# A change to a kernel

A Trainium2 kernel in Tile for eight cores. Each change is traced through the code before it is run; then its result is given, and at the end why.

## The inputs

From the reference program:

~~~python
D_MODEL = 1024
BATCH = 1
SEQ = 256
DEPTH = 2
N_MIXERS = 2
HEAD_DIM = 64
N_MIX_HEADS = 12
W_MIX = N_MIX_HEADS * HEAD_DIM
N_MEM_HEADS = 4
W_MEM = N_MEM_HEADS * HEAD_DIM
N_MEM = 256
GMLP_CHUNK = 128
MOBA_BLOCK = 256
MOBA_TOPK = 3
MOBA_Q_BLOCK = 64
D_FF = int(math.ceil(8 * D_MODEL / 3 / 256) * 256)
ALPHA = (2.0 * DEPTH) ** 0.25
BETA = (8.0 * DEPTH) ** -0.25
LN_EPS = 1e-5
kernel_name = "hybrid_gmlp_moba_memxattn_deepnorm"
_drawn_inputs = setup_float32
def setup_float32(seed: int = 0) -> dict:
    key = jax.random.key(0)
    ks = jax.random.split(key, 16)
    n_a = (DEPTH + 1) // 2
    n_b = DEPTH // 2
    D = D_MODEL
    nrm = jax.random.normal
    f32 = jnp.float32
    return {
        "x": nrm(ks[0], (BATCH, SEQ, D), f32),
        "mem": nrm(ks[1], (BATCH, N_MEM, D), f32),
        "a_w_in": nrm(ks[2], (n_a, D, 2 * W_MIX + W_MEM), f32) * D ** -0.5,
        "a_ln_v_g": 1.0 + 0.02 * nrm(ks[3], (n_a, W_MIX), f32),
        "a_ln_v_b": 0.02 * nrm(ks[4], (n_a, W_MIX), f32),
        "a_w_s": nrm(ks[5], (n_a, N_MIX_HEADS, GMLP_CHUNK, GMLP_CHUNK), f32) * GMLP_CHUNK ** -0.5,
        "a_b_s": 1.0 + 0.1 * nrm(ks[6], (n_a, N_MIX_HEADS, GMLP_CHUNK), f32),
        "b_w_in": nrm(ks[7], (n_b, D, 3 * W_MIX + W_MEM), f32) * D ** -0.5,
        "w_mem_kv": nrm(ks[8], (DEPTH, D, 2 * W_MEM), f32) * D ** -0.5,
        "w_mix_out": nrm(ks[9], (DEPTH, W_MIX + W_MEM, D), f32) * (W_MIX + W_MEM) ** -0.5 * BETA,
        "ln_mix_g": 1.0 + 0.02 * nrm(ks[10], (DEPTH, D), f32),
        "ln_mix_b": 0.02 * nrm(ks[11], (DEPTH, D), f32),
        "w_ffn_in": nrm(ks[12], (DEPTH, D, 2 * D_FF), f32) * D ** -0.5,
        "w_ffn_out": nrm(ks[13], (DEPTH, D_FF, D), f32) * D_FF ** -0.5 * BETA,
        "ln_ffn_g": 1.0 + 0.02 * nrm(ks[14], (DEPTH, D), f32),
        "ln_ffn_b": 0.02 * nrm(ks[15], (DEPTH, D), f32),
    }
def setup_float32(seed=0):
    import zlib
    import numpy as np
    out = dict(_drawn_inputs(seed))
    spreads = {}
    factors = {'a_ln_v_g': 99.127, 'a_ln_v_b': 97.308, 'a_b_s': 9.893, 'mem': 3.043, 'w_mem_kv': 2.908}
    for name, (base, spread) in spreads.items():
        noise = np.random.default_rng([zlib.crc32(name.encode()), seed]).standard_normal(out[name].shape)
        drawn = base * np.exp(spread * noise) if base else spread * noise
        out[name] = __import__('jax').numpy.asarray(drawn.astype(out[name].dtype))
    for name, factor in factors.items():
        out[name] = (out[name] * factor).astype(out[name].dtype)
    return out
def setup_inputs():
    return {k: jnp.asarray(v).astype(jnp.bfloat16) for k, v in setup_float32(0).items()}
~~~

## The kernel

This version passes the check below.

~~~python
import concourse.bass as bass
from concourse import mybir
BF = mybir.dt.bfloat16
HF = mybir.dt.float16
F32 = mybir.dt.float32
I32 = mybir.dt.int32
AF = mybir.ActivationFunctionType
OP = mybir.AluOpType
AX = mybir.AxisListType
D = 1024
KT = 8
W_MIX = 768
D_FF = 2816
FF = 352
ALPHA = 4.0 ** 0.25
EPS = 1e-5
BIG = -1.0e30
FT = [(0, 128), (128, 128), (256, 96)]
def input_shard_spec():
    return {"w_ffn_out": (None, ("core_a", "core_b", "hbm"), None)}
ENG = mybir.EngineType
ORDER = """
tA:2 tB tA vA pad:2 tB w_pr:2 vA tB vA w_pr:2 w_fg0 wfA:5 vB:3 w_fg0 vA:2 tM0:2 vB w_fg0 tM1 vA vB w_fg0 w_mo0 w_fu0 vB w_fu0 tM1 vs q cg q km cg sg
w_fu0 km mv pad sg m1 mv m1 m0 w_fu0 lp:2 cg w_fo1:2 m1 u m0 m1 sg u m1 m0 u:2 w_fo1 wfA m0 cg wfA:4 cg sg u w_fg1 cg g1:2 w_fg1 m1:2 m0:4 g0:3 m0:2
wfA:4 g0 g1 w_fg1:2 m1:2 c0 g0:2 c0 m1 g1:2 wfA:2 lA0 w_fo0:2 xA0 g1 lA0 c0 lA0 wfB lA0:4 ms lA0 wfB:3 lB0 fA0 lA0:2 c0 w_fo0 w_fu1:4 xB0 lA0 fA0:2
lB0:5 w_b:3 lA0:5 fA0:4 lB0:5 w_b lB0:4 fA0:5 fB0:3 lB0 fA0:2 fB0:2 w_b fB0 w_b fB0:2 fA0:14 fB0:10 w_b w_mk:2 w_mo1 fA0:2 c1 fB0:9 lA1 c1:2 lA1:2 c1
wfB cb fB0:2 xA1 fB0 cb lA1 wfB mk lA1:2 cb lA1 mw cb lA1:5 mk aA:2 mw lA1:4 aA:8 lB1 xB1 aA wfA aA:2 wfA:2 aA:2 wfA:2 aA:3 lB1:3 aA lB1 aA:3 lB1 aA:2
lB1 aA lB1 aA lB1:5 aB:2 aA lB1:2 aB:5 lB1 aB:15 aA:4 aB aA wfA:12 aA:2 wfA:5 aA:3 aB:6 wfA:8 aB:2 wfA:6 lA2 aB:2 xA2 aB lA2 wfB:5 aB lA2:2 aB:2 lA2:3
fA1:3 lB2 lA2:7 fA1 xB2 fA1 lA2:2 lB2:8 fA1:3 lB2 fA1:6 lB2:4 fB1:4 lB2:2 fB1:2 fA1:4 fB1:2 fA1:7 fB1:3 fA1:3 fB1:7 fA1:2 fB1:12 lA3:4 wfB:12 lB3
lA3:2 lB3:3 lA3:7 lB3:2 lA3:3 wfA:7 lA3:2 lB3:12 lA3 lB3
"""
class Recorder:
    def __init__(self, eng, box):
        self.eng, self.box = eng, box
    def __getattr__(self, name):
        f = getattr(self.eng, name)
        def call(*a, **k):
            r = f(*a, **k)
            if hasattr(r, "ins"):
                self.box[0] = r
            return r
        return call
def advance(g, n):
    for _ in range(n):
        if next(g, StopIteration) is StopIteration:
            return
def drain(g):
    for _ in g:
        pass
def kernel(tc, ins, outs):
    nc = tc.nc
    with tc.sbuf_pool(name="const", bufs=1) as cp, tc.sbuf_pool(name="wts", bufs=1) as wp, \
            tc.sbuf_pool(name="act", bufs=1) as ap, tc.sbuf_pool(name="tmp", bufs=2) as tp, \
            tc.psum_pool(name="psA", bufs=4) as pA, tc.psum_pool(name="psO", bufs=2) as pO, \
            tc.psum_pool(name="psY", bufs=1) as pY, \
            tc.manual_schedule(engines={ENG.PE, ENG.DVE, ENG.Activation, ENG.Pool, ENG.SP}):
        body(tc, nc, ins, outs[0], cp, wp, ap, tp, pA, pO, pY)
def body(tc, nc, ins, out, cp, wp, ap, tp, pA, pO, pY):
    groups = [list(range(8))]
    box = [None]
    sp, act, V, g = nc.sync, Recorder(nc.scalar, box), Recorder(nc.vector, box), nc.gpsimd
    mm = Recorder(nc.tensor, box).matmul
    def wk(ap_):
        return ap_.rearrange("(k p) c -> p k c", p=128)
    def copy_act(o, i, scale=1.0):
        return act.activation(o, i, AF.Copy, scale=scale)
    def bankA(dt=F32, cols=512):
        return pA.tile([128, cols], dt, name="a")
    ybank = [pY.tile([128, 512], F32, name=f"y{h}") for h in range(2)]
    xT = ap.tile([128, KT, 256], BF, name="xT")
    memT = ap.tile([128, KT, 256], BF, name="memT")
    xP = ap.tile([128, 2, D], BF, name="xP")
    memP = ap.tile([128, 2, D], BF, name="memP")
    sp.dma_start(out=xP[:, 0, :], in_=ins["x"][0][0:128, :])
    sp.dma_start(out=xP[:, 1, :], in_=ins["x"][0][128:256, :])
    pq = nc.scalar.partition_id()
    hq = pq // 2
    idn = cp.tile([128, 128], BF, name="idn")
    idh = cp.tile([128, 128], HF, name="idh")
    onesf = cp.tile([128, 128], BF, name="ones")
    onesm = cp.tile([128, 128], BF, name="onesm")
    mskQ = cp.tile([128, 128], BF, name="mskQ")
    mskK = cp.tile([128, 128], BF, name="mskK")
    tril = cp.tile([128, 128], BF, name="tril")
    sel = cp.tile([128, 16], BF, name="sel")
    V.memset(onesf[:], 1.0)
    V.memset(onesm[:], 1.0 / D)
    V.memset(mskQ[:], 0.0)
    V.memset(mskK[:], 0.0)
    g.affine_select(out=idn[:], in_=onesf[:], compare_op=OP.is_equal, fill=0.0, base=0, pattern=[[-1, 128]], channel_multiplier=1)
    g.affine_select(out=tril[:], in_=onesf[:], compare_op=OP.is_ge, fill=0.0, base=0, pattern=[[1, 128]], channel_multiplier=-1)
    pid = sp.partition_id()
    hp = pid // 2
    a_in = wk(ins["a_w_in"][0])
    b_in = wk(ins["b_w_in"][0])
    Wv0 = wp.tile([128, KT, 96], BF, name="Wv0")
    Wu0 = wp.tile([128, KT, 96], BF, name="Wu0")
    Wq0 = wp.tile([128, KT, 64], BF, name="Wq0")
    Wkm = [wp.tile([128, KT, 64], BF, name=f"Wkm{l}") for l in range(2)]
    Wvm = [wp.tile([128, KT, 32], BF, name=f"Wvm{l}") for l in range(2)]
    ws = wp.tile([128, 2, 128], BF, name="ws")
    bs = wp.tile([128, 2, 128], BF, name="bs")
    lvg = wp.tile([128, 96], BF, name="lvg")
    lvbB = wp.tile([128, 96], BF, name="lvbB")
    prow = wp.tile([128, 128], BF, name="prow")
    V.memset(bs[:], 0.0)
    V.memset(lvg[:], 0.0)
    V.memset(prow[64:128, :], 0.0)
    Wmo = [wp.tile([128, D], BF, name=f"Wmo{l}") for l in range(2)]
    Wg = [wp.tile([128, KT, FF], BF, name=f"Wfg{l}") for l in range(2)]
    Wu = [wp.tile([128, KT, FF], BF, name=f"Wfu{l}") for l in range(2)]
    Wo = [wp.tile([128, 3, D], BF, name=f"Wo{l}") for l in range(2)]
    W1 = wp.tile([128, KT, 480], BF, name="W1")
    Wq1, Wk1, Wv1, Wqm1 = W1[:, :, 0:128], W1[:, :, 128:256], W1[:, :, 256:352], W1[:, :, 352:480]
    wkv = [wk(ins["w_mem_kv"][l]) for l in range(2)]
    nc.scalar.dma_start(out=Wv0[:, :, 0:64], in_=a_in[:, :, bass.ds(pq * 64 + 768, 64)])
    nc.scalar.dma_start(out=Wv0[:, :, 64:96], in_=a_in[:, :, bass.ds(pq * 32 + 1280, 32)])
    nc.scalar.dma_start(out=Wq0[:], in_=a_in[:, :, bass.ds(hq * 64 + 1536, 64)])
    nc.scalar.dma_start(out=Wkm[0][:], in_=wkv[0][:, :, bass.ds(hq * 64, 64)])
    for h in range(2):
        sp.dma_start(out=memP[:, h, :], in_=ins["mem"][0][h * 128:h * 128 + 128, :])
    sp.dma_start(out=Wu0[:, :, 0:64], in_=a_in[:, :, bass.ds(pid * 64, 64)])
    sp.dma_start(out=Wu0[:, :, 64:96], in_=a_in[:, :, bass.ds(pid * 32 + 512, 32)])
    sp.dma_start(out=Wvm[0][:], in_=wkv[0][:, :, bass.ds(pid * 32 + 256, 32)])
    def load_mo(l):
        w = ins["w_mix_out"][l]
        return [sp.dma_start(out=Wmo[l][0:64, :], in_=w[bass.ds(pid * 64, 64), :]),
                sp.dma_start(out=Wmo[l][64:96, :], in_=w[bass.ds(pid * 32 + 512, 32), :]),
                sp.dma_start(out=Wmo[l][96:128, :], in_=w[bass.ds(pid * 32 + 768, 32), :])]
    def load_fi(l, k0):
        w = wk(ins["w_ffn_in"][l])
        return [sp.dma_start(out=Wg[l][:, k0:k0 + 4, :], in_=w[:, k0:k0 + 4, bass.ds(pid * FF, FF)]),
                sp.dma_start(out=Wu[l][:, k0:k0 + 4, :], in_=w[:, k0:k0 + 4, bass.ds(pid * FF + D_FF, FF)])]
    def load_fo(l):
        w2 = ins["w_ffn_out"][l]
        return [sp.dma_start(out=Wo[l][0:rn, i, :], in_=w2[r0:r0 + rn, :]) for i, (r0, rn) in enumerate(FT)]
    def ld(dst, src):
        return [sp.dma_start(out=dst, in_=src)]
    fi = [wk(ins["w_ffn_in"][l]) for l in range(2)]
    def fg(l, k0):
        return ld(Wg[l][:, k0:k0 + 2, :], fi[l][:, k0:k0 + 2, bass.ds(pid * FF, FF)])
    def fu(l, k0):
        return ld(Wu[l][:, k0:k0 + 2, :], fi[l][:, k0:k0 + 2, bass.ds(pid * FF + D_FF, FF)])
    def fo(l, i):
        r0, rn = FT[i]
        return ld(Wo[l][0:rn, i, :], ins["w_ffn_out"][l][r0:r0 + rn, :])
    def bw(dst, c0, n):
        return ld(dst, b_in[:, :, bass.ds(c0, n)])
    later = dict(
        pr=[lambda i=i, nm=nm: ld(prow[16 * i:16 * i + 16, :], ins[nm].rearrange("l (k p) -> (l k) p", p=128))
            for i, nm in enumerate(["ln_mix_g", "ln_mix_b", "ln_ffn_g", "ln_ffn_b"])],
        mo0=[lambda: load_mo(0)],
        fg0=[lambda k=k: fg(0, k) for k in (0, 2, 4, 6)],
        fu0=[lambda k=k: fu(0, k) for k in (0, 2, 4, 6)],
        fo0=[lambda i=i: fo(0, i) for i in range(3)],
        b=[lambda: bw(Wq1[:, :, 0:64], pid * 64, 64),
           lambda: bw(Wq1[:, :, 64:128], hp * 64 + 512, 64),
           lambda: bw(Wqm1[:, :, 64:128], hp * 64 + 2304, 64),
           lambda: bw(Wk1[:, :, 0:64], pid * 64 + 768, 64),
           lambda: bw(Wk1[:, :, 64:128], hp * 64 + 1280, 64),
           lambda: bw(Wv1[:, :, 0:64], pid * 64 + 1536, 64),
           lambda: bw(Wv1[:, :, 64:96], pid * 32 + 2048, 32)],
        mk=[lambda: ld(Wkm[1][:], wkv[1][:, :, bass.ds(hp * 64, 64)]),
            lambda: ld(Wvm[1][:], wkv[1][:, :, bass.ds(pid * 32 + 256, 32)])],
        mo1=[lambda: load_mo(1)],
        fg1=[lambda k=k: fg(1, k) for k in (0, 2, 4, 6)],
        fu1=[lambda k=k: fu(1, k) for k in (0, 2, 4, 6)],
        fo1=[lambda i=i: fo(1, i) for i in range(3)])
    def weights_gen(group):
        for f in later[group]:
            for d in f():
                tc.add_manual_dep(d.ins, box[0].ins.name, mybir.DependencyInfo(mybir.DependencyClass.Sync, mybir.DependencyReason.DATA), reason="weights in the order of their use")
            yield
    Vx = ap.tile([128, 2, 4, 33], BF, name="Vx")
    Vmx = ap.tile([128, 2, 2, 33], BF, name="Vmx")
    V.memset(Vx[:], 1.0)
    V.memset(Vmx[:], 1.0)
    nc.scalar.preload_act_table_set("exp_and_others")
    V.tensor_copy(idh[:], idn[:])
    with nc.allow_low_precision("0/1 selector"):
        V.tensor_reduce(out=sel[:], in_=idn[:].rearrange("p (r q) -> p q r", r=8), axis=AX.X, op=OP.add)
    prm = cp.tile([128, 4, 2, 8], F32, name="prm")
    gbt = cp.tile([128, 2, 2, 8, 2], HF, name="gbt")
    gsc = cp.tile([128, 4, 2, 8], F32, name="gsc")
    st_own = ap.tile([128, 2, 2], F32, name="st_own")
    st_all = ap.tile([128, 8, 2, 2], F32, name="st_all")
    NST = 4
    pb = [[ap.tile([128, D], BF, name=f"pb{s}{h}") for h in range(2)] for s in range(NST)]
    rc = [[ap.tile([128, D], BF, name=f"rc{s}{h}") for h in range(2)] for s in range(NST)]
    xs = [[ap.tile([128, 8, 16], HF, name=f"xs{s}{h}") for h in range(2)] for s in range(NST)]
    xg = [[ap.tile([128, 8, 8, 16], HF, name=f"xg{s}{h}") for h in range(2)] for s in range(NST - 1)]
    fin = [ap.tile([128, D], BF, name=f"fin{h}") for h in range(2)]
    xa = [[ap.tile([128, 8, 16], HF, name=f"xa{s}{h}") for h in range(2)] for s in range(NST)]
    Dsel = cp.tile([128, 2, 8], F32, name="Dsel")
    cgb = cp.tile([128, 2], F32, name="cgb")
    V.tensor_reduce(out=Dsel[:], in_=idn[:, 0:64].rearrange("p (a l k) -> p l k a", a=4, l=2), axis=AX.X, op=OP.add)
    V.tensor_reduce(out=cgb[:], in_=idn[:, 0:64].rearrange("p (t i q) -> p i t q", t=2, i=2), axis=AX.XY, op=OP.add)
    V.tensor_scalar(out=cgb[:, 0:1], in0=cgb[:, 0:1], scalar1=-0.375 * ALPHA, scalar2=None, op0=OP.mult)
    V.tensor_scalar(out=cgb[:, 1:2], in0=cgb[:, 1:2], scalar1=ALPHA, scalar2=None, op0=OP.mult)
    mrow = [[ap.tile([128, 8, 16], HF, name=f"mrow{s}{h}") for h in range(2)] for s in range(NST)]
    for r in mrow[1:]:
        for t in r:
            V.memset(t[:], 0.0)
    sto = [[ap.tile([128, 24], F32, name=f"sto{s}{h}") for h in range(2)] for s in range(NST - 1)]
    sta = [[ap.tile([128, 8, 24], F32, name=f"sta{s}{h}") for h in range(2)] for s in range(NST - 1)]
    for r in sto:
        for t in r:
            V.memset(t[:], 0.0)
    shared = [st_all[:], fin[0][:], fin[1][:]] + [t[:] for l in (rc, xg, sta) for r in l for t in r]
    with tc.collective(replica_groups=groups, shared_outs=shared, sems=2 + 5 * NST - 2 + NST - 1 + 1) as cc:
        sems = list(cc.sems)
        pa = g.partition_id()
        ha = pa // 2
        g.dma_start(out=ws[:, 0, :], in_=ins["a_w_s"][0][bass.ds(pa, 1)].rearrange("g t s -> (g t) s"))
        g.dma_start(out=ws[:, 1, :], in_=ins["a_w_s"][0][bass.ds(ha + 8, 1)].rearrange("g t s -> (g t) s"))
        g.dma_start(out=bs[0:1, 0, :], in_=ins["a_b_s"][0][bass.ds(pa, 1), :])
        g.dma_start(out=bs[0:1, 1, :], in_=ins["a_b_s"][0][bass.ds(ha + 8, 1), :])
        for t, nm, p in ((lvg, "a_ln_v_g", 1), (lvbB, "a_ln_v_b", 128)):
            for c0, n, off in ((0, 64, pa * 64), (64, 32, pa * 32 + 512)):
                g.dma_start(out=t[0:p, c0:c0 + n], in_=ins[nm][:, bass.ds(off, n)].to_broadcast([p, n]))
        def gather(dst, src, pat, rearr=False):
            s = sems.pop(0)
            kw = dict(rearrange=pat) if rearr else dict(repeat=pat)
            inc = cc.remote_dma_broadcast_einops(dst, src, remote_sem=s, **kw)
            cc.wait_inc(s, inc, acquire=[dst])
        def rsqrt_gen(v, shape, tag, res, dst=None, V=V):
            y0 = tp.tile(shape, I32, name="y0" + tag)
            V.tensor_scalar(out=y0[:], in0=v.bitcast(I32), scalar1=-0.5, scalar2=float(0x5F3759DF), op0=OP.mult, op1=OP.add)
            yield
            yf = y0[:].bitcast(F32)
            t = tp.tile(shape, F32, name="t" + tag)
            V.tensor_tensor(out=t[:], in0=v, in1=yf, op=OP.mult)
            yield
            w = tp.tile(shape, F32, name="w" + tag)
            V.tensor_tensor(out=w[:], in0=t[:], in1=yf, op=OP.mult)
            yield
            q = tp.tile(shape, F32, name="q" + tag)
            V.scalar_tensor_tensor(out=q[:], in0=w[:], scalar=-10.0 / 3.0, in1=w[:], op0=OP.add, op1=OP.mult)
            yield
            if dst is None:
                dst = tp.tile(shape, F32, name="r" + tag)[:]
            V.scalar_tensor_tensor(out=dst, in0=q[:], scalar=5.0, in1=yf, op0=OP.add, op1=OP.mult)
            res.append(dst)
            yield
        def evac_gen(s, h, o, scale):
            dst = pb[s][h]
            V.tensor_scalar(out=dst[:, 0:512], in0=o[0][:], scalar1=scale, scalar2=None, op0=OP.mult)
            yield
            e = copy_act(dst[:, 512:1024], o[1][:], scale)
            gather(rc[s][h][:], dst[:], "R (S p) f -> S (R p) f", rearr=True)
            yield
        def mix_out(l, h, mixT):
            o = [pO.tile([128, 512], F32, name="o") for _ in range(2)]
            for n in range(2):
                mm(o[n][:], mixT[:], Wmo[l][:, n * 512:n * 512 + 512], start=True, stop=True)
            return o
        def ln_gen(s, h, typ, l):
            last = s + 1 == NST
            gi = gsc[:, typ, l, :].unsqueeze(2).to_broadcast([128, 8, 16])
            y = ybank[h][:, 0:128].rearrange("p (k t) -> p k t", k=8)
            st = ybank[h][:, 128:160].rearrange("p (a t) -> p a t", a=2)
            mm(y, idn[:], xa[s][h][:], start=True, stop=False)
            if s:
                mm(y, prow[:], mrow[s][h][:], start=False, stop=False)
            for k in range(KT):
                mm(y[:, k, :], rc[s][h][:, k * 128:k * 128 + 128], sel[:], start=False, stop=(k == KT - 1))
            yield
            yb = tp.tile([128, 8, 2, 16], BF, name="yb")
            copy_act(yb[:, :, 0, :], y)
            yield
            act.activation(yb[:, :, 1, :], y, AF.Square)
            yield
            for k in range(KT):
                mm(st, onesm[:], yb[:, k, :, :], start=(k == 0), stop=(k == KT - 1))
            yield
            msq = tp.tile([128, 16], F32, name="msq")
            act.activation(msq[:], st[:, 0, :], AF.Square)
            yield
            if last:
                me = tp.tile([128, 16], F32, name="me")
                copy_act(me[:], st[:, 0, :])
            else:
                copy_act(sto[s][h][0:1, 16:24].bitcast(HF), st[0:1, 0, :])
            yield
            v = tp.tile([128, 16], F32, name="v")
            V.scalar_tensor_tensor(out=v[:], in0=st[:, 1, :], scalar=EPS, in1=msq[:], op0=OP.add, op1=OP.subtract)
            yield
            if last:
                d = tp.tile([128, 8, 16], F32, name="d")
                V.tensor_tensor(out=d[:], in0=y, in1=me[:].unsqueeze(1).to_broadcast([128, 8, 16]), op=OP.subtract)
                yield
                dg = tp.tile([128, 8, 16], F32, name="dgl")
                V.tensor_tensor(out=dg[:], in0=d[:], in1=gi, op=OP.mult)
                yield
            res = []
            r = tp.tile([128, 16], F32, name="rr")[:] if last else sto[s][h][:, 0:16]
            yield from rsqrt_gen(v[:], [128, 16], "l", res, r)
            rb = r.unsqueeze(1).to_broadcast([128, 8, 16])
            if last:
                z = tp.tile([128, 8, 16], F32, name="z")
                V.tensor_tensor(out=z[:], in0=dg[:], in1=rb, op=OP.mult)
                yield
                V.tensor_tensor(out=xs[s][h][:], in0=z[:], in1=prm[:, typ + 1, l, :].unsqueeze(2).to_broadcast([128, 8, 16]), op=OP.add)
                yield
                pt = bankA(HF, D)
                for k in range(KT):
                    nc.tensor.transpose(pt[0:16, k * 128:k * 128 + 128], xs[s][h][:, k, :], idh[:])
                yield
                ot = ap.tile([16, D], BF, name=f"ot{h}")
                copy_act(ot[:, 0:512], pt[0:16, 0:512])
                yield
                V.tensor_copy(ot[:, 512:1024], pt[0:16, 512:1024])
                gather(fin[h][:], ot[:], "R t f -> S (R t) f")
                sp.dma_start(out=out[0, h * 128:h * 128 + 128, :], in_=fin[h][:])
            else:
                V.scalar_tensor_tensor(out=sto[s][h][32:33, 16:24].bitcast(HF), in0=v[32:33, :], scalar=0.140625, in1=r[32:33, :], op0=OP.mult, op1=OP.mult)
                gather(sta[s][h][:], sto[s][h][:], "R p f -> S p R f")
                yield
                V.scalar_tensor_tensor(out=xa[s + 1][h][:], in0=xs[s][h][:], scalar=ALPHA, in1=rb, op0=OP.mult, op1=OP.mult)
                yield
                p0 = 16 * typ
                mr = tp.tile([128, 16], F32, name="mr")
                V.scalar_tensor_tensor(out=mr[p0:p0 + 32, :], in0=st[p0:p0 + 32, 0, :], scalar=cgb[p0:p0 + 32, 0:1], in1=r[p0:p0 + 32, :], op0=OP.mult, op1=OP.mult)
                yield
                V.scalar_tensor_tensor(out=mrow[s + 1][h][p0:p0 + 32], in0=mr[p0:p0 + 32, :].unsqueeze(1).to_broadcast([32, 8, 16]), scalar=cgb[p0:p0 + 32, 1:2], in1=Dsel[p0:p0 + 32, l, :].unsqueeze(2).to_broadcast([32, 8, 16]), op0=OP.add, op1=OP.mult)
            yield
        def xs_gen(s, h, typ, l):
            y = ybank[h][:, 0:128].rearrange("p (k t) -> p k t", k=8)
            V.tensor_tensor(out=xs[s][h][:], in0=y, in1=gsc[:, typ, l, :].unsqueeze(2).to_broadcast([128, 8, 16]), op=OP.mult)
            gather(xg[s][h][:], xs[s][h][:], "R p k t -> S p R k t")
            yield
        def r_of(s, h):
            return sta[s][h][:, :, 0:16]
        def ms_of(s, h):
            return sta[s][h][:, :, 16:24].bitcast(HF)
        def r_col(s, h, c, tag):
            jk = tp.tile([128, 8, 16], F32, name="jr")
            o = tp.tile([128, 1], F32, name="rc" + tag)
            V.scalar_tensor_tensor(out=jk[:], in0=idn[:].rearrange("p (r t) -> p r t", r=8), scalar=c, in1=r_of(s, h), op0=OP.mult, op1=OP.mult, accum_out=o[:])
            return o
        def neg_max_diag(sap, tag):
            m = tp.tile([128, 1], F32, name="m" + tag)
            V.tensor_reduce(out=m[:], in_=sap, axis=AX.X, op=OP.max, negate=True)
            yield
            dg = tp.tile([128, 128], BF, name="dg" + tag)
            V.tensor_scalar(out=dg[:], in0=idn[:], scalar1=m[:], scalar2=None, op0=OP.mult)
            return dg
        gv = [ap.tile([128, 96], F32, name=f"gv{h}") for h in range(2)]
        def fill_gen(h):
            while True:
                mm(ybank[h][:, 320:448], onesf[:], onesm[:], start=True, stop=True)
                yield
        filler = [fill_gen(h) for h in range(2)]
        advance(filler[0], 22)
        pv = nc.vector.partition_id()
        def tr_gen(dst, src, h):
            pt = bankA(BF, D)
            for k in range(KT):
                nc.tensor.transpose(pt[:, k * 128:k * 128 + 128], src[:, h, k * 128:k * 128 + 128], idn[:])
            yield
            dv, pv_ = dst[:, :, h * 128:h * 128 + 128], pt[:].rearrange("p (k t) -> p k t", k=8)
            V.tensor_copy(dv, pv_)
            yield
            if dst is xT:
                V.tensor_scalar(out=xa[0][h][:], in0=xT[:, :, bass.ds(pv * 16 + h * 128, 16)], scalar1=ALPHA, scalar2=None, op0=OP.mult)
                yield
        def v_gen(h):
            ps = bankA()
            v = ps[:, 0:96]
            for k in range(KT):
                mm(v, xT[:, k, h * 128:h * 128 + 128], Wv0[:, k, :], start=(k == 0), stop=(k == KT - 1))
            yield
            jk = tp.tile([128, 96], F32, name="jk")
            yield from gelu2(gv[h][:], v, [128, 96], "v", st_own[:, h, 0:1])
            yield
            act.activation(jk[:], gv[h][:], AF.Square, accum_out=st_own[:, h, 1:2])
            yield
        def vs_gen():
            gather(st_all[:], st_own[:], "R p h f -> S p R h f")
            yield
        def gelu2(dst, u, shape, tag, acc=None):
            uq = tp.tile(shape, F32, name="uq" + tag)
            act.activation(uq[:], u, AF.Square)
            yield
            ui = tp.tile(shape, F32, name="ui" + tag)
            V.scalar_tensor_tensor(out=ui[:], in0=uq[:], scalar=1.0 / 0.044715, in1=u, op0=OP.add, op1=OP.mult)
            yield
            ut = tp.tile(shape, F32, name="ut" + tag)
            act.activation(ut[:], ui[:], AF.Tanh, scale=0.044715 * 0.7978845608028654)
            yield
            kw = {} if acc is None else dict(accum_out=acc)
            V.scalar_tensor_tensor(out=dst, in0=ut[:], scalar=1.0, in1=u, op0=OP.add, op1=OP.mult, **kw)
        def mask_gen():
            g.affine_select(out=mskQ[:], in_=mskQ[:], compare_op=OP.is_ge, fill=BIG, base=0, pattern=[[-1, 128]], channel_multiplier=1)
            g.affine_select(out=mskK[:], in_=mskK[:], compare_op=OP.is_ge, fill=BIG, base=0, pattern=[[1, 128]], channel_multiplier=-1)
            yield
        KmT = [ap.tile([128, 256], HF, name=f"KmT{l}") for l in range(2)]
        V.memset(KmT[0][64:128, :], 0.0)
        def memk_gen(l):
            ps = bankA()
            p0 = 64 * l
            for k in range(KT):
                mm(ps[p0:p0 + 64, 0:256], Wkm[l][:, k, :], memT[:, k, :], start=(k == 0), stop=(k == KT - 1))
            yield
            V.tensor_copy(KmT[l][p0:p0 + 64, :], ps[p0:p0 + 64, 0:256])
            yield
        def memv_gen(l):
            ps = bankA()
            for j in range(2):
                for k in range(KT):
                    mm(ps[:, j * 32:j * 32 + 32], memT[:, k, j * 128:j * 128 + 128], Wvm[l][:, k, :], start=(k == 0), stop=(k == KT - 1))
            yield
            V.tensor_copy(Vmx[:, l, :, 0:32], ps[:, 0:64].rearrange("p (a b) -> p a b", a=2))
            yield
        qT0 = ap.tile([128, 256], HF, name="qT0")
        V.memset(qT0[64:128, :], 0.0)
        def q_gen():
            ps = bankA()
            for k in range(KT):
                mm(ps[0:64, 0:256], Wq0[:, k, :], xT[:, k, :], start=(k == 0), stop=(k == KT - 1))
            yield
            V.tensor_copy(qT0[0:64, :], ps[0:64, 0:256])
            yield
        mixT = [[ap.tile([128, 128], BF, name=f"mixT{l}{h}") for h in range(2)] for l in range(2)]
        def mem_gen(h):
            sq = bankA()
            mm(sq[:, 0:256], qT0[:, h * 128:h * 128 + 128], KmT[0][:], start=True, stop=True)
            yield
            dg = yield from neg_max_diag(sq[:, 0:256], "m")
            yield
            sk = bankA()
            for j in range(2):
                mm(sk[:, j * 128:j * 128 + 128], KmT[0][:, j * 128:j * 128 + 128], qT0[:, h * 128:h * 128 + 128], start=(j == 0), stop=False)
            mm(sk[:, 0:256].rearrange("p (j t) -> p j t", j=2), onesf[:], dg[:].unsqueeze(1).to_broadcast([128, 2, 128]), start=False, stop=True)
            yield
            PT = tp.tile([128, 2, 128], BF, name="PTm")
            act.activation(PT[:].rearrange("p a b -> p (a b)"), sk[:, 0:256], AF.Exp, scale=0.125)
            yield
            po = bankA()
            for j in range(2):
                mm(po[:, 0:33], PT[:, j, :], Vmx[:, 0, j, :], start=(j == 0), stop=(j == 1))
            yield
            rcp = tp.tile([128, 1], F32, name="rcpm")
            V.reciprocal(rcp[:], po[:, 32:33])
            yield
            mq = tp.tile([128, 32], BF, name="mqm")
            V.tensor_scalar(out=mq[:], in0=po[:, 0:32], scalar1=rcp[:], scalar2=None, op0=OP.mult)
            yield
            mm(po[96:128, 128:256], mq[:], idn[:], start=True, stop=True)
            yield
            copy_act(mixT[0][h][96:128, :], po[96:128, 128:256])
            yield
        wT = cp.tile([128, 2, 128], BF, name="wT")
        Cg = cp.tile([96, 128], F32, name="Cg")
        gcol = cp.tile([96, 1], F32, name="gcol")
        def const_gen():
            for i in range(2):
                pt = bankA(BF, 1024)
                nc.tensor.transpose(pt[:, 0:128], ws[:, i, :], idn[:])
                yield
                V.tensor_tensor(out=wT[:, i, :], in0=pt[:, 0:128], in1=tril[:], op=OP.mult)
                yield
            psc = bankA()
            for (r0, rn, i) in ((0, 64, 0), (64, 32, 1)):
                mm(psc[r0:r0 + rn, 0:128], lvbB[:, r0:r0 + rn], wT[:, i, :], start=True, stop=False)
                mm(psc[r0:r0 + rn, 0:128], onesf[:, 0:rn], bs[:, i, :], start=False, stop=True)
            mm(psc[0:96, 128:129], lvg[:], onesf[:, 0:1], start=True, stop=True)
            yield
            V.tensor_scalar(out=Cg[:], in0=psc[0:96, 0:128], scalar1=0.5, scalar2=None, op0=OP.mult)
            V.tensor_scalar(out=gcol[:], in0=psc[0:96, 128:129], scalar1=0.5, scalar2=None, op0=OP.mult)
            yield
        uT = ap.tile([96, 256], BF, name="uT")
        def u_gen():
            ps = bankA()
            u = ps[0:96, 0:256]
            for k in range(KT):
                mm(u, Wu0[:, k, :], xT[:, k, :], start=(k == 0), stop=(k == KT - 1))
            yield
            yield from gelu2(uT[:], u, [96, 256], "u")
            yield
        zz = [ap.tile([128, 96], BF, name=f"zv{h}") for h in range(2)]
        def stats_gen():
            def tl(name, dt=F32):
                return tp.tile([128, 2], dt, name=name)
            def ts(o, i, a, b, op0, op1):
                g.tensor_scalar(out=o, in0=i, scalar1=a, scalar2=b, op0=op0, op1=op1)
            def tt(o, a, b, op):
                g.tensor_tensor(out=o, in0=a, in1=b, op=op)
            mean = tp.tile([128, 2, 2], F32, name="mean")
            V.tensor_reduce(out=mean[:], in_=st_all[:].rearrange("p r h f -> p h f r"), axis=AX.X, op=OP.add)
            yield
            mv, e2, m2, vv, tv, wv, w3, qv, q5, rv = (tl(n) for n in ("mv", "e2", "m2", "vv", "tv", "wv", "w3", "qv", "q5", "rv"))
            y0 = tl("y0v", I32)
            yf = y0[:].bitcast(F32)
            ts(mv[:], mean[:, :, 0], 1.0 / W_MIX, None, OP.mult, OP.bypass)
            ts(e2[:], mean[:, :, 1], 1.0 / W_MIX, EPS * 4.0, OP.mult, OP.add)
            tt(m2[:], mv[:], mv[:], OP.mult)
            tt(vv[:], e2[:], m2[:], OP.subtract)
            ts(y0[:], vv[:].bitcast(I32), -0.5, float(0x5F3759DF), OP.mult, OP.add)
            tt(tv[:], vv[:], yf, OP.mult)
            tt(wv[:], tv[:], yf, OP.mult)
            ts(w3[:], wv[:], -10.0 / 3.0, None, OP.add, OP.bypass)
            tt(qv[:], w3[:], wv[:], OP.mult)
            ts(q5[:], qv[:], 5.0, 0.375, OP.add, OP.mult)
            tt(rv[:], q5[:], yf, OP.mult)
            yield
            for h in range(2):
                V.tensor_scalar(out=zz[h][:], in0=gv[h][:], scalar1=mv[:, h:h + 1], scalar2=rv[:, h:h + 1], op0=OP.subtract, op1=OP.mult)
                yield
        def gate_gen(h):
            sv = bankA()
            mm(sv[0:64, 0:128], zz[h][:, 0:64], wT[:, 0, :], start=True, stop=True)
            mm(sv[64:96, 0:128], zz[h][:, 64:96], wT[:, 1, :], start=True, stop=True)
            yield
            gt = tp.tile([96, 128], F32, name="gt")
            V.scalar_tensor_tensor(out=gt[:], in0=sv[0:96, 0:128], scalar=gcol[:], in1=Cg[:], op0=OP.mult, op1=OP.add)
            yield
            V.tensor_tensor(out=mixT[0][h][0:96, :], in0=gt[:], in1=uT[:, h * 128:h * 128 + 128], op=OP.mult)
            yield
            o = mix_out(0, h, mixT[0][h])
            yield
            yield from evac_gen(0, h, o, 1.0)
        def lp_gen():
            pt = bankA(BF, 1024)
            nc.tensor.transpose(pt[:, 0:128], prow[:], idn[:])
            yield
            V.tensor_copy(prm[:].rearrange("p a b c -> p (a b c)"), pt[:, 0:64])
            V.tensor_scalar(out=gsc[:], in0=prm[:], scalar1=0.375, scalar2=None, op0=OP.mult)
            for i in range(2):
                V.tensor_scalar(out=gbt[:, i, :, :, 0], in0=prm[:, 2 * i], scalar1=-0.375, scalar2=None, op0=OP.mult)
                V.tensor_copy(gbt[:, i, :, :, 1], prm[:, 2 * i + 1])
            yield
        crow = [cp.tile([128, 2 * FF], HF, name=f"crow{l}") for l in range(2)]
        crb = cp.tile([128, 480], HF, name="crb")
        for c_ in crow:
            V.memset(c_[:], 0.0)
        def pad_gen():
            def zero(t, n):
                act.activation(t, onesf[:, 0:1].to_broadcast([128, n]), AF.Copy, scale=0.0)
            zero(crb[:], 480)
            yield
            zero(qz[:].rearrange("p h i t -> p (h i t)"), 512)
            yield
            act.activation(KmT[1][0:64, :], onesf[0:64, 0:1].to_broadcast([64, 256]), AF.Copy, scale=0.0)
            act.activation(Wqm1[:, :, 0:64], onesf[:, 0:64].unsqueeze(1).to_broadcast([128, KT, 64]), AF.Copy, scale=0.0)
            yield
        qz = cp.tile([128, 2, 2, 128], HF, name="qz")
        def rows_of(parts, gb, dst, tag):
            ps = bankA()
            for i, (W, c0, r0) in enumerate(parts):
                for k in range(KT):
                    mm(ps[:, 2 * i:2 * i + 2], W[:, k, c0:c0 + 128], gb[:, k, :], start=(i == 0 and k == 0), stop=(i + 1 == len(parts) and k == KT - 1))
            yield
            n = len(parts)
            cc = cp.tile([128, n, 64], HF, name="cc" + tag)
            V.memset(cc[:], 0.0)
            V.tensor_copy(cc[:].rearrange("p i (a b) -> p i a b", b=32)[:, :, :, 0], ps[:, 0:2 * n].rearrange("p (i c) -> p i c", c=2))
            yield
            pr = bankA(HF, D)
            for i, (W, c0, r0) in enumerate(parts):
                nc.tensor.transpose(pr[0:64, r0:r0 + 128], cc[:, i, :], idh[:])
            yield
            w = parts[-1][2] + 128
            copy_act(dst[0:64, 0:w], pr[0:64, 0:w])
            yield
        def crow_gen(l):
            return rows_of([(W, c0, j * FF + c0) for j, W in enumerate((Wg[l], Wu[l])) for c0 in (0, 128, FF - 128)], gbt[:, 0, l], crow[l], f"f{l}")
        def crb_gen():
            return rows_of([(W1, c0, c0) for c0 in (0, 128, 224, 352)], gbt[:, 1, 0], crb, "b")
        def ffn_gen(l, h):
            s = 2 * l
            src = xg[s][h]
            ms, r = ms_of(s, h), r_of(s, h)
            hT = tp.tile([128, 3, 128], BF, name="hT")
            G, U = bankA(), bankA()
            for ps, W in ((G, Wg[l]), (U, Wu[l])):
                for i, (c0, cn) in enumerate(FT):
                    for k in range(KT):
                        mm(ps[0:cn, i * 128:i * 128 + 128], W[:, k, c0:c0 + cn], src[:, :, k, :], start=(i == 0 and k == 0), stop=False)
                    yield
            for j, ps in ((1, U), (0, G)):
                for i in (2, 0, 1):
                    c0, cn = FT[i]
                    mm(ps[0:cn, i * 128:i * 128 + 128], crow[l][:, j * FF + c0:j * FF + c0 + cn], ms, start=False, stop=(i == 1))
                yield
            t1 = tp.tile([128, 3, 128], F32, name="t1")
            th = tp.tile([128, 3, 128], F32, name="th")
            gu = tp.tile([128, 3, 128], F32, name="gu")
            us = tp.tile([128, 3, 128], F32, name="us")
            def ps_(t, i):
                return t[0:FT[i][1], i * 128:i * 128 + 128]
            def f_us(i):
                copy_act(us[0:FT[i][1], i, :], ps_(U, i))
            def f_th(i):
                act.activation(th[0:FT[i][1], i, :], t1[0:FT[i][1], i, :], AF.Tanh, scale=0.5)
            def f_t1(i):
                n = FT[i][1]
                V.tensor_tensor(out=t1[0:n, i, :].rearrange("p (r t) -> p r t", r=8), in0=ps_(G, i).rearrange("p (r t) -> p r t", r=8), in1=r[0:n], op=OP.mult)
            def f_gu(i):
                n = FT[i][1]
                V.tensor_tensor(out=gu[0:n, i, :], in0=ps_(G, i), in1=us[0:n, i, :], op=OP.mult)
            def f_h(i):
                n = FT[i][1]
                V.scalar_tensor_tensor(out=hT[0:n, i, :], in0=th[0:n, i, :], scalar=1.0, in1=gu[0:n, i, :], op0=OP.add, op1=OP.mult)
            o = [pO.tile([128, 512], F32, name="o") for _ in range(2)]
            def f_o(i):
                c0, cn = FT[i]
                for n in range(2):
                    mm(o[n][:], hT[0:cn, i, :], Wo[l][0:cn, i, n * 512:n * 512 + 512], start=(i == 0), stop=(i == 2))
            for f, i in ((f_us, 0), (f_t1, 0), (f_th, 0), (f_us, 1), (f_t1, 1), (f_gu, 0), (f_th, 1), (f_h, 0), (f_us, 2),
                         (f_t1, 2), (f_o, 0), (f_gu, 1), (f_th, 2), (f_h, 1), (f_gu, 2), (f_o, 1), (f_h, 2), (f_o, 2)):
                f(i)
                yield
            c = r_col(s, h, 0.5 ** 0.5, "f")
            yield
            c2 = tp.tile([128, 1], F32, name="c2")
            V.tensor_tensor(out=c2[:], in0=c[:], in1=c[:], op=OP.mult)
            yield
            yield from evac_gen(2 * l + 1, h, o, c2[:])
        KsT = ap.tile([128, 256], HF, name="KsT")
        def attn_gen(h):
            src, ms, r = xg[1][h], ms_of(1, h), r_of(1, h)
            nk = (h + 1) * 128
            nh = h + 1
            t1, t2 = bankA(), bankA()
            proj = ((t1[:, 0:128], Wq1, 0, 128), (t1[:, 256:384], Wqm1, 352, 128), (t1[:, 128:256], Wk1, 128, 128))
            for ps, W, c0, n in proj:
                for k in range(KT):
                    mm(ps, W[:, k, :], src[:, :, k, :], start=(k == 0 and W is Wq1), stop=False)
                yield
            xc = tp.tile([128, KT, 128], HF, name="xc")
            V.tensor_copy(xc[:].rearrange("p k (r t) -> p k r t", r=8), src[:].rearrange("p r k t -> p k r t"))
            yield
            for k in range(KT):
                mm(t2[:, 0:96], xc[:, k, :], Wv1[:, k, :], start=(k == 0), stop=False)
            yield
            msc = tp.tile([128, 128], HF, name="msc")
            copy_act(msc[:].rearrange("p (r t) -> p r t", r=8), ms)
            yield
            for ps, W, c0, n in proj:
                mm(ps, crb[:, c0:c0 + n], ms, start=False, stop=(W is Wk1))
            yield
            qmT = tp.tile([128, 128], HF, name="qmT")
            for p0, p1, dst, ps in ((0, 128, qmT[:], proj[1][0]), (64, 128, qz[:, h, 1, :], proj[0][0]), (0, 128, KsT[:, h * 128:h * 128 + 128], proj[2][0]), (0, 64, qz[:, h, 0, :], proj[0][0])):
                V.tensor_tensor(out=dst[p0:p1, :].rearrange("p (r t) -> p r t", r=8), in0=ps[p0:p1, :].rearrange("p (r t) -> p r t", r=8), in1=r[p0:p1], op=OP.mult)
                yield
            bank = (ybank[h], bankA(), bankA())
            nm, dgs, P = [None] * 3, [None] * 3, [None] * 3
            def a_s(i, ps, c0):
                if i == 2:
                    mm(ps[:, 0:256], qmT[:], KmT[1][:], start=True, stop=True)
                else:
                    mm(ps[:, c0:c0 + nk], qz[:, h, i, :], KsT[:, 0:nk], start=True, stop=False)
                    mm(ps[:, c0 + nk - 128:c0 + nk], idn[:], mskQ[:], start=False, stop=True)
            def a_max(i, ps, c0):
                nm[i] = tp.tile([128, 1], F32, name=f"nm{i}")
                V.tensor_reduce(out=nm[i][:], in_=ps[:, c0:c0 + (nk if i < 2 else 256)], axis=AX.X, op=OP.max, negate=True)
            def a_dg(i):
                dgs[i] = tp.tile([128, 128], BF, name=f"dg{i}")
                V.tensor_scalar(out=dgs[i][:], in0=idn[:], scalar1=nm[i][:], scalar2=None, op0=OP.mult)
            def a_sk(i, ps, c0):
                K, q = (KsT, qz[:, h, i, :]) if i < 2 else (KmT[1], qmT[:])
                nj = nh if i < 2 else 2
                for j in range(nj):
                    mm(ps[:, c0 + j * 128:c0 + j * 128 + 128], K[:, j * 128:j * 128 + 128], q, start=(j == 0), stop=False)
                if i < 2:
                    mm(ps[:, c0 + h * 128:c0 + h * 128 + 128], idn[:], mskK[:], start=False, stop=False)
                mm(ps[:, c0:c0 + nj * 128].rearrange("p (j t) -> p j t", j=nj), onesf[:], dgs[i][:].unsqueeze(1).to_broadcast([128, nj, 128]), start=False, stop=True)
            def a_exp(i, ps, c0):
                n = nk if i < 2 else 256
                P[i] = tp.tile([128, 256], BF, name=f"PT{i}")
                act.activation(P[i][:, 0:n], ps[:, c0:c0 + n], AF.Exp, scale=0.125)
            for i in (2, 1, 0):
                a_s(i, bank[i], 0)
                yield
                a_max(i, bank[i], 0)
                yield
            for i in (2, 1, 0):
                a_dg(i)
                yield
            mm(t2[:, 0:96], msc[:], crb[:, 256:352], start=False, stop=True)
            yield
            rcv = r_col(1, h, 1.0, "a")
            yield
            act.activation(Vx[:, h, 0:3, 0:32], t2[:, 0:96].rearrange("p (a b) -> p a b", a=3), AF.Copy, scale=rcv[:])
            yield
            bank = (ybank[h], bankA(), bankA())
            for i in (2, 1, 0):
                a_sk(i, bank[i], 0)
                yield
                a_exp(i, bank[i], 0)
                yield
            po = bankA()
            for j in range(2):
                mm(po[:, 99:132], P[2][:, j * 128:j * 128 + 128], Vmx[:, 1, j, :], start=(j == 0), stop=(j == 1))
            for j in range(nh):
                mm(po[:, 0:66], P[0][:, j * 128:j * 128 + 128], Vx[:, j, 0:2, :], start=(j == 0), stop=(j == nh - 1))
            for j in range(nh):
                mm(po[:, 66:99], P[1][:, j * 128:j * 128 + 128], Vx[:, j, 2, :], start=(j == 0), stop=(j == nh - 1))
            yield
            pg = po[:, 0:132].rearrange("p (a b) -> p a b", a=4)
            rcp = tp.tile([128, 4], F32, name="rcp")
            V.reciprocal(rcp[:], pg[:, :, 32])
            yield
            mq = tp.tile([128, 4, 32], BF, name="mq")
            V.tensor_tensor(out=mq[:], in0=pg[:, :, 0:32], in1=rcp[:].unsqueeze(2).to_broadcast([128, 4, 32]), op=OP.mult)
            yield
            pt = bankA(BF, 1024)
            nc.tensor.transpose(pt[:, 0:128], mq[:].rearrange("p a b -> p (a b)"), idn[:])
            yield
            copy_act(mixT[1][h][:], pt[:, 0:128])
            yield
            o = mix_out(1, h, mixT[1][h])
            yield
            yield from evac_gen(2, h, o, 1.0)
        gens = {}
        def run(order):
            for step in order.split():
                name, _, n = step.partition(":")
                if n == "*":
                    drain(gens[name])
                else:
                    advance(gens[name], int(n or 1))
        gens.update(tA=tr_gen(xT, xP, 0), tB=tr_gen(xT, xP, 1), tM0=tr_gen(memT, memP, 0), tM1=tr_gen(memT, memP, 1),
                    vA=v_gen(0), vB=v_gen(1), km=memk_gen(0), mv=memv_gen(0), q=q_gen(), vs=vs_gen(), cg=const_gen(), ms=mask_gen(),
                    m0=mem_gen(0), m1=mem_gen(1), u=u_gen(),
                    sg=stats_gen(), g0=gate_gen(0))
        gens.update(lp=lp_gen(), g1=gate_gen(1),
            lA0=ln_gen(0, 0, 0, 0), lB0=ln_gen(0, 1, 0, 0), fA0=ffn_gen(0, 0), fB0=ffn_gen(0, 1),
            lA1=ln_gen(1, 0, 2, 0), lB1=ln_gen(1, 1, 2, 0), aA=attn_gen(0), aB=attn_gen(1),
            lA2=ln_gen(2, 0, 0, 1), lB2=ln_gen(2, 1, 0, 1), fA1=ffn_gen(1, 0), fB1=ffn_gen(1, 1),
            lA3=ln_gen(3, 0, 2, 1), lB3=ln_gen(3, 1, 2, 1),
            xA0=xs_gen(0, 0, 0, 0), xB0=xs_gen(0, 1, 0, 0), xA1=xs_gen(1, 0, 2, 0), xB1=xs_gen(1, 1, 2, 0), xA2=xs_gen(2, 0, 0, 1), xB2=xs_gen(2, 1, 0, 1),
            **{"w_" + n: weights_gen(n) for n in later},
            wfA=filler[0], wfB=filler[1], pad=pad_gen(), c0=crow_gen(0), c1=crow_gen(1), cb=crb_gen(), mk=memk_gen(1), mw=memv_gen(1))
        run(ORDER)
        del gens["wfA"], gens["wfB"]
        for g_ in gens.values():
            drain(g_)
~~~

## The check

Each version is built for the chip and then run in the instruction-level simulator with its race detector on. The run must end, and the outputs must be finite and agree with the reference within bounds. A version can fail by a data race, a semaphore race, a deadlock, NaN or inf, wrong values, a read of memory that it has not written, or a refusal by the build. The simulator fills memory that was never written with NaN and refuses most reads of bytes that still belong to an earlier tile. Tile gives a tile its slot at its first write; tiles of one tag take their slots in the order in which the code first writes them, while other ready work may be reordered; a deadlock over slots is found when the kernel is built.

## Change 1, to the kernel above

~~~diff
--- before.py
+++ after.py
@@ -20,14 +20,13 @@
     return {"w_ffn_out": (None, ("core_a", "core_b", "hbm"), None)}
 ENG = mybir.EngineType
 ORDER = """
-tA:2 tB tA vA pad:2 tB w_pr:2 vA tB vA w_pr:2 w_fg0 wfA:5 vB:3 w_fg0 vA:2 tM0:2 vB w_fg0 tM1 vA vB w_fg0 w_mo0 w_fu0 vB w_fu0 tM1 vs q cg q km cg sg
-w_fu0 km mv pad sg m1 mv m1 m0 w_fu0 lp:2 cg w_fo1:2 m1 u m0 m1 sg u m1 m0 u:2 w_fo1 wfA m0 cg wfA:4 cg sg u w_fg1 cg g1:2 w_fg1 m1:2 m0:4 g0:3 m0:2
-wfA:4 g0 g1 w_fg1:2 m1:2 c0 g0:2 c0 m1 g1:2 wfA:2 lA0 w_fo0:2 xA0 g1 lA0 c0 lA0 wfB lA0:4 ms lA0 wfB:3 lB0 fA0 lA0:2 c0 w_fo0 w_fu1:4 xB0 lA0 fA0:2
-lB0:5 w_b:3 lA0:5 fA0:4 lB0:5 w_b lB0:4 fA0:5 fB0:3 lB0 fA0:2 fB0:2 w_b fB0 w_b fB0:2 fA0:14 fB0:10 w_b w_mk:2 w_mo1 fA0:2 c1 fB0:9 lA1 c1:2 lA1:2 c1
-wfB cb fB0:2 xA1 fB0 cb lA1 wfB mk lA1:2 cb lA1 mw cb lA1:5 mk aA:2 mw lA1:4 aA:8 lB1 xB1 aA wfA aA:2 wfA:2 aA:2 wfA:2 aA:3 lB1:3 aA lB1 aA:3 lB1 aA:2
-lB1 aA lB1 aA lB1:5 aB:2 aA lB1:2 aB:5 lB1 aB:15 aA:4 aB aA wfA:12 aA:2 wfA:5 aA:3 aB:6 wfA:8 aB:2 wfA:6 lA2 aB:2 xA2 aB lA2 wfB:5 aB lA2:2 aB:2 lA2:3
-fA1:3 lB2 lA2:7 fA1 xB2 fA1 lA2:2 lB2:8 fA1:3 lB2 fA1:6 lB2:4 fB1:4 lB2:2 fB1:2 fA1:4 fB1:2 fA1:7 fB1:3 fA1:3 fB1:7 fA1:2 fB1:12 lA3:4 wfB:12 lB3
-lA3:2 lB3:3 lA3:7 lB3:2 lA3:3 wfA:7 lA3:2 lB3:12 lA3 lB3
+tA tB pad:2 tA:2 vA tB:2 wfA:4 tM0 vA:2 w_mo1 tM0 q vA tM1 vA q w_mk tM1 vB cg vA km vB:3 cg w_mk w_fg0:4 w_mo0 w_pr vB:2 cg:2 mv cg pad km vs mv
+w_pr:3 m0 sg m1 w_fu0 m0 u m1 w_fu0 cg u m1:2 w_fu0 sg m0:2 m1 u m0 mw:2 u:2 wfA:9 m0 sg:2 m1 m0 g1 m1 m0:3 g0 w_fu0 m1:3 g1:2 wfA:2 g1 lp w_fo0 g0:2
+mk g1:2 g0 lp mk g0:2 lB0 ms xB0 c0 lB0:5 w_fo0:2 w_b c0 lB0:2 w_b lA0:2 xA0 lB0:5 c0:2 fB0:2 lB0:2 lA0:9 fA0:3 lA0:5 fA0:3 lB0 w_b:5 w_fg1 fA0:2
+fB0:6 fA0:20 fB0:10 fA0:2 fB0:10 lA1 fB0:2 cb xA1 lA1:3 cb:2 lA1:3 cb wfB lB1 lA1:3 aA lA1 lB1:3 aA:3 lA1:5 lB1:4 aA:2 xB1 lB1:4 aA:5 wfA:4 aA:11 aB
+w_fg1:3 w_fu1:3 lB1:2 aB:3 w_fu1 aA:4 aB aA aB:2 lB1:2 w_fo1 aB:4 w_fo1:2 wfB:11 aB:11 aA:5 aB wfA:11 aA aB aA aB:2 aA aB:2 aA:2 c1 aB c1 aB wfA:7 lA2
+aB:4 xA2 wfB:4 aB lA2:3 aB:2 c1 lA2:3 c1 fA1:2 lA2:4 fA1 lA2:3 lB2 lA2:2 xB2 lB2 fA1 lB2 fA1 lB2 fA1 lB2:4 fA1:2 lB2:2 fA1 fB1:3 lB2:6 fB1:4 fA1:6 fB1
+fA1:13 fB1:10 fA1:2 fB1:4 tl fB1:8 lA3:3 wfB:8 lA3:10 lB3:3 wfA:6 lB3:5 lA3 lB3:4 lA3 lB3 wfA:13 lB3 lA3 lB3:2
 """
 class Recorder:
     def __init__(self, eng, box):
@@ -294,7 +293,14 @@
                 yield
             res = []
             r = tp.tile([128, 16], F32, name="rr")[:] if last else sto[s][h][:, 0:16]
-            yield from rsqrt_gen(v[:], [128, 16], "l", res, r)
+            if last:
+                lv = tp.tile([128, 16], F32, name="lv")
+                act.activation(lv[:], v[:], AF.Ln, scale=0.140625)
+                yield
+                act.activation(r, lv[:], AF.Exp, scale=-0.5)
+                yield
+            else:
+                yield from rsqrt_gen(v[:], [128, 16], "l", res, r)
             rb = r.unsqueeze(1).to_broadcast([128, 8, 16])
             if last:
                 z = tp.tile([128, 8, 16], F32, name="z")
@@ -713,6 +719,9 @@
             o = mix_out(1, h, mixT[1][h])
             yield
             yield from evac_gen(2, h, o, 1.0)
+        def table_gen():
+            nc.scalar.preload_act_table_set("natural_log_exp_and_others")
+            yield
         gens = {}
         def run(order):
             for step in order.split():
@@ -732,7 +741,7 @@
             lA3=ln_gen(3, 0, 2, 1), lB3=ln_gen(3, 1, 2, 1),
             xA0=xs_gen(0, 0, 0, 0), xB0=xs_gen(0, 1, 0, 0), xA1=xs_gen(1, 0, 2, 0), xB1=xs_gen(1, 1, 2, 0), xA2=xs_gen(2, 0, 0, 1), xB2=xs_gen(2, 1, 0, 1),
             **{"w_" + n: weights_gen(n) for n in later},
-            wfA=filler[0], wfB=filler[1], pad=pad_gen(), c0=crow_gen(0), c1=crow_gen(1), cb=crb_gen(), mk=memk_gen(1), mw=memv_gen(1))
+            wfA=filler[0], wfB=filler[1], pad=pad_gen(), tl=table_gen(), c0=crow_gen(0), c1=crow_gen(1), cb=crb_gen(), mk=memk_gen(1), mw=memv_gen(1))
         run(ORDER)
         del gens["wfA"], gens["wfB"]
         for g_ in gens.values():
~~~

### Trace

1. The diff, in order.
   - `ORDER` is rewritten. It changes the issue order on PE, DVE, ACT, Pool and SP, and so the order of the writes in tag `a` (4 PSUM banks), tag `o` (2), both `ybank`s and the `tp` tags, and of the `sems.pop(0)` calls.
   - In `ln_gen`, when `last`, `rsqrt_gen` gives way to Ln then Exp on ACT through a new tile `lv` [128,16] F32. The other stages keep `rsqrt_gen`.
   - `table_gen` adds a preload of `natural_log_exp_and_others`.
   - `gens` gains `tl`.

2. Does the new formula give the same scale? `rsqrt_gen` ends in `(q + 5.0) * yf` with q = (w-10/3)w. At w = 1 that is 8/3, so r is 8/3 of 1/sqrt(v). The new r is exp(-0.5·ln(0.140625 v)) = v^-0.5/0.375, again 8/3. `gsc` holds 0.375·gamma, so the product is unchanged. `v` is variance plus EPS and so positive for Ln. `res` is not read afterwards. `lv` and `rr` are written before they are read, and both are SBUF fp32, legal for ACT. Closed.

3. Do the activation functions meet the right table? The Trainium skill (ScalarE activation LUTs) puts exp and ln in `natural_log_exp_and_others`, with cheap functions as filler in every set; Tanh is a different matter. `fB1` runs 3+4+1+10+4 = 22 steps before `tl`. The sixth U/G step, two crow steps and the list starting at step 9 put `(f_th, 2)` at step 21. `fA1` has done all 30. After `tl` only Copy, Square, Ln and Exp remain. The attention Exps precede it. Closed by step 21 < 22.

4. Does an early consumer read before its producer is traced?
   - `tA tB pad:2 tA:2 vA tB:2`: `xT` half 0 is copied before `vA`, and half 1 before `q` and `vB`. Both `tM` finish before `km` and `mv`.
   - `vA` gets 1+2+1+1+1 = 5 steps, then one more after the first `cg`, 6 in all. `vB` gets 1+3+2 = 6. `vs` follows both, so `st_own` is full.
   - `pad` needs `crb`, `qz` and `KmT`, all created before `run`. Its third step writes `KmT[1][0:64]` and columns 352:416 of `W1`; the DMA for `Wqm1` takes 416:480, with no overlap.
   - `w_mk` is issued twice before `mw` and `mk`. `w_pr` gets 1+3 = 4 before `lp`. `sg:2` writes `zz` before `g1` and `g0`, `cg` is finished (six steps) before their step 2, and `u` has its five.
   - `mixT[0][h]` rows 96:128 come from step 10 of `m0` and `m1`; each precedes its `mix_out`, and `w_mo0` is earlier. No read is early.

5. Are the layer 0 weights and parameters in time? `w_fg0:4` and four `w_fu0` precede `c0`. `lp` completes before `xB0`, which reads `gsc`, and before `c0`, which reads `gbt`. `w_fo0` gets 1+2 = 3 before the first `f_o`. `w_b` gets 1+1+5 = 7 before `cb`. `w_mo1` is in line 1. `w_fg1` has 1+3, `w_fu1` 3+1, and both precede `c1`; `w_fo1` 1+2 precedes `fA1`. Each manual dependency points to `box[0]`, an instruction already traced, so no SP queue cycle follows from it.

6. Do four `a` banks suffice? Middle stretch, line 2:
   - It starts with `psc` live. `m0` makes 2, `m1` 3, `m0` step 2 leaves 2, `u` makes 3, `m1` step 2 leaves 2, `cg` leaves 1 (`u`).
   - `m1:2` and `m0:2` make 3; the two exps leave 1; `mw:2` adds and frees one; `u:2` leaves 0.
   - Then `m0` po, `m1` po and `g1` make 3, `m0:3` leaves 2, `g0` makes 3.

   FFN 0: `fB0:2` holds G, `fA0:3` makes 2, `fA0:3` makes 3, `fB0:6` makes 4. `fA0:20` then frees two. FFN 1 also peaks at 4, after `c1` freed its bank. Attention: `A.t2`, `B.t1`, one score bank and `B.t2` never exceed 4. In the tail, `lA3` and `lB3` hold one transpose bank each. The limit is never crossed.

7. Can tag `o` cycle? `g1` writes its pair, `g1:2` evacuates, then `g0` writes. `fA0` has its steps 29 and 30 before `fB0:10` reaches `f_o(0)` (step 19). `aA:2` finishes evacuation before `aB` reaches step 35. `fA1:2` comes before `fB1:4` reaches step 19. Each pair is released first.

8. Do the LN stages meet their gathers? A non-last `ln_gen` has 16 steps, with the `sta` gather at 13, `xa` at 14 and `mrow` at 16.
   - `lB0` is 1+5+2+5 = 13 before `fB0`, then 2+1. `xB0` precedes step 14. `lA0` is 2+9+5 = 16, with `xA0` after step 2.
   - `lA1` starts after `fA0` step 30 and `lA0` step 16; `lB1` after `fB0` step 30.
   - `aA` takes `msc` (step 6) after `lA1` reached 16. `aB` takes it with `lB1` at 14, past 13.
   - `lA2` reaches 14 before `fA1` step 7; `lB2` is at 16 before `fB1` step 7.
   - `lA3` and `lB3` follow step 30 of `fA1` and `fB1`.

   Every consumer is later than its gather.

9. Do `ybank` reuse and the fillers destroy data? A filler writes columns 320:448 with `start=True`. The Trainium skill (PSUM) says that clears only written bits of the bank, not data. Each y accumulation is emitted within one step, and the score groups in `a_s` and `a_sk` are too, so no filler on the in-order PE falls inside an open group. `aA` reaches its `ybank[0]` scores after `lA1` step 16; `aB` uses `ybank[1]` after `lB1` step 16; `lA2` begins after the `aA` exp from that bank. In the tail, `wfA:6` follows `lA3` step 13, past its reads of y. Closed.

10. Could the gather order mismatch? `g1` now sends before `g0`, and `lB0` before `lA0`, but the trace is the same on all cores, so each popped semaphore belongs to the same transfer everywhere. The gathers number 1+8+6+6+2 = 23, below the 24 requested.

11. Are the `tp` tags with two slots safe? `v`, `msq`, `yb` and `y0l` are held by at most the two halves. `lv` has exactly two uses. `msc`, `hT`, `t1` and `us` have one A and one B per stage, the older stage finished first.

12. Weighing: no step produced a fault. The riskiest new access is the last-stage Ln/Exp under a changed table, closed by `tl` standing after the last Tanh; next is the four-bank peak in the FFN, closed by the counts in step 6. The forecast is a pass, with residual risk in a miscounted step of the new schedule.

Verdict before the run: it passes the check (chance of passing: 88 in 100).

### Result

The version passed the check.

## Why change 1 passed

A near version read memory that it had not written, or went out of bounds:

~~~text
concourse.bass_interp.WorkerFailure: Worker process crashed during simulation: 1 (exit code 1), 2 (exit code 1), 3 (exit code 1), 4 (exit code 1), 5 (exit code 1), 6 (exit code 1), 7 (exit code 1), 8 (exit code 1)
Worker 1 raised RuntimeError: Attempt to read data for sbuf tensor xa00_220 (id: 78) accessed memory that's uninitialized
(The other workers' errors are in this exception's `raised`, and on stderr.)
~~~

From that version to this one (the hunks that bear on the fault; 3 others are left out):

~~~diff
--- before.py
+++ after.py
@@ -21,12 +21,11 @@
 ENG = mybir.EngineType
 ORDER = """
-tA:2 tB w_fg0 vA pad tB w_fg0:2 tB vA vB vA:3 vB tM0 vA vB w_fg0 tM0 vB tM1 w_pr:3 vB:2 w_pr tM1 q w_mo0 km pad vs q km cg w_fu0:2 m1 cg:2 sg m1 m0 sg
-mv:2 pad cg:2 w_fu0 m1 w_fu0 m0 m1 m0:2 w_mo1 cg lp u m1 lp sg m0:2 u m1 w_mk m0 g0 m1 sg u:2 g0 m1:3 w_mk w_fo0:2 m0:3 u g0 g1:2 g0:2 c0 g1 g0 g1
-c0:2 g1:2 lA0 c0 mk xA0 lA0 lB0 w_fo0 lA0:2 mk lB0 mw lA0:2 xB0 fA0 lA0:2 fA0 ms mw w_b:2 lA0 lB0 w_b lB0:2 lA0:4 w_b lB0:4 fA0:3 lB0 w_b lB0 fA0:3
-w_b:2 fA0:6 fB0:3 w_fg1 fA0:3 lB0:4 fB0:2 lB0 fA0:9 w_fg1 fA0:2 lA0:3 fB0:2 fA0:2 fB0 cb fB0:14 lA1 fB0:3 xA1 fB0:2 cb lA1:5 fB0:3 cb:2 lA1:7 aA:4 lB1
-lA1 aA lA1:2 aA:2 xB1 aA lB1:3 aA:2 lB1 aA:3 lB1:2 aA:3 lB1 aA aB:2 lB1 aA:2 w_fg1:2 lB1 aA:2 aB w_fo1 lB1 aA:2 lB1 w_fo1 aA lB1 aB w_fo1 w_fu1 lB1:3
-w_fu1:2 aA:3 aB:4 w_fu1 aB:14 aA:5 aB wfA:12 aA aB aA aB:2 aA aB:2 tA aA:2 aB:4 c1 aB lA2 aB:2 xA2 c1 aB lA2 c1 lA2 aB lA2 fA1 lA2:5 fA1 lB2 c1 lA2:4
-fA1:2 xB2 fA1 lB2:3 lA2:3 lB2:8 fA1:6 fB1:2 lB2:3 fA1 fB1 fA1 fB1 fA1:2 lB2 fB1:3 fA1:3 fB1 fA1:10 fB1:10 fA1:2 wfA:10 fB1:10 lA3 fB1:2 lA3:2 wfB:9
-lA3:6 wfB:10 lB3:6 lA3:8 lB3:2 lA3 lB3:8 wfA:18 lB3:2 lA3 lB3
+tA tB pad:2 tA:2 vA tB:2 wfA:4 tM0 vA:2 w_mo1 tM0 q vA tM1 vA q w_mk tM1 vB cg vA km vB:3 cg w_mk w_fg0:4 w_mo0 w_pr vB:2 cg:2 mv cg pad km vs mv
+w_pr:3 m0 sg m1 w_fu0 m0 u m1 w_fu0 cg u m1:2 w_fu0 sg m0:2 m1 u m0 mw:2 u:2 wfA:9 m0 sg:2 m1 m0 g1 m1 m0:3 g0 w_fu0 m1:3 g1:2 wfA:2 g1 lp w_fo0 g0:2
+mk g1:2 g0 lp mk g0:2 lB0 ms xB0 c0 lB0:5 w_fo0:2 w_b c0 lB0:2 w_b lA0:2 xA0 lB0:5 c0:2 fB0:2 lB0:2 lA0:9 fA0:3 lA0:5 fA0:3 lB0 w_b:5 w_fg1 fA0:2
+fB0:6 fA0:20 fB0:10 fA0:2 fB0:10 lA1 fB0:2 cb xA1 lA1:3 cb:2 lA1:3 cb wfB lB1 lA1:3 aA lA1 lB1:3 aA:3 lA1:5 lB1:4 aA:2 xB1 lB1:4 aA:5 wfA:4 aA:11 aB
+w_fg1:3 w_fu1:3 lB1:2 aB:3 w_fu1 aA:4 aB aA aB:2 lB1:2 w_fo1 aB:4 w_fo1:2 wfB:11 aB:11 aA:5 aB wfA:11 aA aB aA aB:2 aA aB:2 aA:2 c1 aB c1 aB wfA:7 lA2
+aB:4 xA2 wfB:4 aB lA2:3 aB:2 c1 lA2:3 c1 fA1:2 lA2:4 fA1 lA2:3 lB2 lA2:2 xB2 lB2 fA1 lB2 fA1 lB2 fA1 lB2:4 fA1:2 lB2:2 fA1 fB1:3 lB2:6 fB1:4 fA1:6 fB1
+fA1:13 fB1:10 fA1:2 fB1:4 tl fB1:8 lA3:3 wfB:8 lA3:10 lB3:3 wfA:6 lB3:5 lA3 lB3:4 lA3 lB3 wfA:13 lB3 lA3 lB3:2
 """
 class Recorder:
~~~

The near version broke at the seed of the first layer norm. `tr_gen` writes `xa[0][h]` only in its third step, under `if dst is xT:`, and `ln_gen` reads it in its first matmul, `mm(y, idn[:], xa[s][h][:], start=True, stop=False)`. So tA and tB each need three steps before `lA0` and `lB0`. The code gives this rule, and the message confirms it.

The near version's `ORDER` opens with `tA:2` and issues the third tA step only late, in `aB:2 tA aA:2`, long after `lA0 c0 mk xA0`. In the simulator the first matmul of `lA0` therefore read `xa00` unwritten, and the message names that tensor (`name=f"xa{s}{h}"`, s = 0, h = 0). tB had its three steps there.

The new order begins `tA tB pad:2 tA:2 vA tB:2`: 1+2 steps for each, all before the first `lB0` and `lA0` in the third line. The passing kernel was protected the same way, by `tA:2 tB tA`.

The new Ln/Exp tail keeps its scale: 0.140625 is 0.375 squared. Its preload stands after the last Tanh, since fB1 has done 3+4+1+10+4 = 22 steps before `tl` and that Tanh is step 21.

On a chip. No chip run of this version is shown, and a pass in the simulator leaves that open.

The trace in hindsight. Steps 3, 6 and 7 closed the table, PSUM and output-bank risks, and their counts hold. The place where the near version broke was not tested: step 4 follows tA and tB only as writers of `xT`, and no step asks who writes `xa[0][h]` before `lA0`. Its "No read is early" was right but not shown for that tile.

Step 4 is false where it says "1+2+1+1+1 = 5 steps, then one more": that sum is 6. vA takes 1+2+1+1 = 5 before the first `cg` and one after it, so its total of 6 stands.

Step 6 leaves the first line of `ORDER` uncounted; there the peak is three banks. The pass settles the doubt about a miscounted step, in the simulator.

To carry over. When a reordered schedule string drives generators, count each producer's steps up to the exact step that writes a tile, here the third step of `tr_gen` for `xa[0][h]`, before the step of its reader that reads it, here the first step of `ln_gen`.
